# A change to a kernel

A Trainium2 kernel in Tile. Each change is traced through the code before it is run; then its result is given, and at the end why.

## The inputs

From the reference program:

~~~python
D_MODEL = 1024
BATCH = 1
SEQ = 256
DEPTH = 1
DEC_BATCH = 1
DEC_SEQ = 256
PAST_LEN = 128
GRID_W = 64
N_MEM = 256
MLSTM_HEADS = 4
MLSTM_DH = D_MODEL // 8
MLSTM_W = MLSTM_HEADS * MLSTM_DH
MLSTM_CHUNK = 128
ATTN_DH = 128
ATTN_HEADS = D_MODEL // ATTN_DH
KV_HEADS = 2
ATTN_GROUP = ATTN_HEADS // KV_HEADS
ATTN_W = ATTN_HEADS * ATTN_DH
Q_BLOCK = 128
ROPE_AXIS_DIM = ATTN_DH // 2
ROPE_THETA = 10000.0
MEM_HEADS = 4
MEM_DH = 128
MEM_W = MEM_HEADS * MEM_DH
N_BRANCH = 3
D_FF = ((8 * D_MODEL // 3 + 127) // 128) * 128
CONV_W = 3
DEEPNORM_ALPHA = (2.0 * DEPTH) ** 0.25
DEEPNORM_BETA = (8.0 * DEPTH) ** -0.25
LN_EPS = 1e-5
IN_SPLITS = (MLSTM_W, MLSTM_W, MLSTM_W, MLSTM_W, 4 * MLSTM_HEADS,
             ATTN_W, KV_HEADS * ATTN_DH, KV_HEADS * ATTN_DH, MEM_W, N_BRANCH * D_MODEL)
IN_W = sum(IN_SPLITS)
kernel_name = "hybrid_mlstm_gqa_mem_encoder"
~~~

The reference program's inputs, by name, type and shape:

~~~text
x_prompt: float32 [1, 256, 1024]
x_sample: float32 [1, 256, 1024]
mem_prompt: float32 [1, 256, 1024]
mem_sample: float32 [1, 256, 1024]
ln_in_g: float32 [1024]
ln_in_b: float32 [1024]
w_in: float32 [1, 1024, 7184]
mlstm_gate_bias: float32 [1, 16]
mlstm_conv_w: float32 [1, 3, 1024]
mlstm_conv_b: float32 [1, 1024]
mlstm_norm_g: float32 [1, 512]
attn_q_norm_g: float32 [1, 128]
attn_k_norm_g: float32 [1, 128]
w_mem_kv: float32 [1, 1024, 1024]
w_branch_mlstm: float32 [1, 512, 1024]
w_branch_attn: float32 [1, 1024, 1024]
w_branch_mem: float32 [1, 512, 1024]
w_out: float32 [1, 1024, 1024]
ln1_g: float32 [1, 1024]
ln1_b: float32 [1, 1024]
w_ffn_up: float32 [1, 1024, 5632]
ffn_conv_w: float32 [1, 3, 5632]
ffn_conv_b: float32 [1, 5632]
w_ffn_down: float32 [1, 2816, 1024]
ln2_g: float32 [1, 1024]
ln2_b: float32 [1, 1024]
~~~

## The kernel

This version passes the check below. Parts that the changes do not touch are left out, as marked.

~~~python
import math
from collections import deque
from contextlib import ExitStack
import numpy as np
import concourse.bass as bass
import concourse.tile as tile
from concourse import mybir
from concourse.masks import make_identity
from concourse._compat import with_exitstack
F32 = mybir.dt.float32
F32R = mybir.dt.float32r
AF = mybir.ActivationFunctionType
ALU = mybir.AluOpType
AX = mybir.AxisListType
P = 128
D = 1024
KT = D // P
T = 256
NT = 512
NTT = NT // P
HM = 4
# ... lines 22 to 24 left out
DFF = 2816
NF = DFF // P
EPS = 1e-5
ALPHA = 2.0 ** 0.25
SCALE = DH ** -0.5
# ... lines 30 to 43 stand in the diff
        self.pd = pool("pd", 4, space=bass.MemoryType.PSUM)
        self.pa = pool("pa", 4, space=bass.MemoryType.PSUM)
        self.dram = pool("dram", 1, space=bass.MemoryType.DRAM)
        self.jobs = []
        self.side = deque()
    def a(self, name, dtype=F32):
        return self.acts.tile([P, 512], dtype, tag="a", name=name)
    def ps(self, name, dense=False):
        if dense:
            return self.pd.tile([P, 512], F32, tag="pd", name=name)
        return self.pa.tile([P, 512], F32, tag="pa", name=name)
    def sm(self, shape, tag, bufs=2):
        return self.small.tile(shape, F32, tag=tag, name=tag, bufs=bufs)
    def split(self, src, name, scale=None):
        nc = self.nc
        hi, lo = self.a(f"{name}h", F32R), self.a(f"{name}l", F32R)
        n = src.free_size()
        h, l = hi[:, :n], lo[:, :n]
        if scale is None:
            nc.scalar.copy(h, src)
            nc.vector.tensor_tensor(l, src, h.bitcast(F32), op=ALU.subtract)
        else:
            nc.scalar.activation(h, src, AF.Copy, scale=scale)
            nc.vector.scalar_tensor_tensor(
# ... lines 68 to 74 stand in the diff
        nc.sync.dma_start(
            raw[:, :n].rearrange("p (k c) -> p k c", k=nk),
            w[k0 * P : (k0 + nk) * P, c0 : c0 + ncol].rearrange("(k p) c -> p k c", p=P),
# ... lines 78 to 85 stand in the diff
            out, in_, self.mhalf.to_broadcast(list(in_.shape)), op=ALU.pow
        )
    def mm3(self, ps, lh, ll, rh, rl, first, last):
        mm = self.nc.tensor.matmul
        mm(ps, lh, rh, start=first, stop=False)
        mm(ps, lh, rl, start=False, stop=False)
        mm(ps, ll, rh, start=False, stop=last)
    def stat(self, chunk, sub, x, evac, name, k0=0):
        def run():
            wh, wl = chunk()
            ps = self.ps(name, dense=True)
            nk = wh.shape[1]
            c = slice(sub * P, sub * P + P)
            for k in range(nk):
                xh, xl = x[k0 + k]
                self.mm3(ps, wh[:, k, c], wl[:, k, c], xh, xl, k == 0, k == nk - 1)
# ... lines 102 to 129 stand in the diff
                    ts = slice(t * P, t * P + P)
                    for kk in range(2):
                        k = 2 * c + kk
                        xh, xl = x[k]
                        mm = self.nc.tensor.matmul
                        o = box[t][:, :ncol]
                        mm(o, xh[:, ts], wh[:, kk, :], start=(k == 0), stop=False)
                        mm(o, xh[:, ts], wl[:, kk, :], start=False, stop=False)
# ... lines 138 to 146 stand in the diff
    def add_flush(self):
        self.jobs.append((None, self.flush))
    def run_jobs(self):
# ... lines 150 to 165 stand in the diff
        make_identity(nc, self.ident)
        self.anti = cst.tile([P, P], F32, name="anti")
        nc.gpsimd.memset(self.anti, 0.0)
        nc.gpsimd.affine_select(
# ... lines 170 to 177 stand in the diff
        for sgn in (1, -1):
            m = cst.tile([P, P], F32, name=f"mask{sgn}")
            nc.gpsimd.memset(m, 0.0)
            nc.gpsimd.affine_select(
                out=m, in_=m, compare_op=ALU.is_ge, fill=NEG,
                base=0, pattern=[[sgn, P]], channel_multiplier=-sgn,
            )
            self.mask.append(m)
    def late_constants(self):
        nc, io, cst = self.nc, self.io, self.cst
        rows = self.a("rows")[:56, :].rearrange("p (j c) -> p j c", j=4)
        nc.vector.memset(rows, 0.0)
        for j in range(3):
            nc.sync.dma_start(rows[0:44, j, :], io["ffn_conv_w"][0, j].rearrange("(f p) -> f p", p=P))
            nc.sync.dma_start(rows[44:52, j, :], io["mlstm_conv_w"][0, j].rearrange("(f p) -> f p", p=P))
        nc.sync.dma_start(rows[0:44, 3, :], io["ffn_conv_b"][0].rearrange("(f p) -> f p", p=P))
        nc.sync.dma_start(rows[44:52, 3, :], io["mlstm_conv_b"][0].rearrange("(f p) -> f p", p=P))
        nc.sync.dma_start(rows[52:56, 0, :], io["mlstm_norm_g"][0].rearrange("(f p) -> f p", p=P))
        ps = self.ps("colp")
        for j in range(4):
            nc.tensor.transpose(ps[:, j * 56 : j * 56 + 56], rows[:, j, :], self.ident[:56, :56])
        self.col = cst.tile([P, 4, 56], F32, name="col")
# ... lines 200 to 207 left out
        for which, nm in (("q", "attn_q_norm_g"), ("k", "attn_k_norm_g")):
# ... lines 209 to 219 left out
    def gains(self, g, b):
        out = []
        for v in (g, b):
            v = v[0] if len(v.shape) == 2 else v
            t = [self.a("gain") for _ in range(2)]
            for h in range(2):
                self.nc.sync.dma_start(t[h], v[h * 512 : h * 512 + 512].partition_broadcast(P))
            out.append(t)
        return out
    def layer_norm(self, y, gb):
        nc = self.nc
        st = self.sm([P, 2, 6], "lnst")
        for h in range(2):
            nc.vector.bn_stats(st[:, h, :], y[h])
        mv = self.sm([P, 2], "lnmv")
        nc.vector.bn_aggr(mv, st.rearrange("p a b -> p (a b)"))
        r = self.sm([P, 2], "lnr")
        nc.vector.tensor_scalar(r[:, 0:1], mv[:, 1:2], EPS, None, op0=ALU.add)
        self.rsqrt(r[:, 1:2], r[:, 0:1])
        for h in range(2):
            nc.vector.scalar_tensor_tensor(
                y[h], y[h], mv[:, 0:1], gb[0][h], op0=ALU.subtract, op1=ALU.mult
            )
            nc.vector.scalar_tensor_tensor(
                y[h], y[h], r[:, 1:2], gb[1][h], op0=ALU.mult, op1=ALU.add
            )
    def transposed(self, rows, name):
        out = []
        for f in range(KT):
            ps = self.ps(f"{name}p{f}")
            for t in range(NTT):
                nc_in = rows[t][f // 4][:, (f % 4) * P : (f % 4) * P + P]
# ... lines 252 to 270 stand in the diff
        q, prob, probT, o = {}, {}, {}, {}
        def scores(h, g):
            ps = self.ps(f"sc{h}{g}")
            kh, kl = kparts(h)
            qh, ql = q[h]
            ks = slice(g * T, g * T + T)
            for qt in range(2):
                qs = slice(g * T + qt * P, g * T + qt * P + P)
                self.mm3(ps[:, qt * T : qt * T + T], qh[:, qs], ql[:, qs], kh[:, ks], kl[:, ks], True, True)
            s3 = ps.rearrange("p (a b) -> p a b", a=2)
            nm = self.sm([P, 2], "nmax", 4)
            nc.vector.tensor_reduce(nm, s3, axis=AX.X, op=ALU.max, negate=True)
            p = self.a("prob")
            rs = self.sm([P, 2], "rsum", 4)
            for qt in range(2):
                nc.scalar.activation(
                    p[:, qt * T : qt * T + T], s3[:, qt, :], AF.Exp,
                    bias=nm[:, qt : qt + 1], accum_out=rs[:, qt : qt + 1],
# ... lines 289 to 316 left out
        steps = []
        n = len(units)
        for i in range(-1, n + 2):
            def f(i=i):
                if i + 1 < n and units[i + 1][1] == 0:
                    q[units[i + 1][0]] = qparts(units[i + 1][0])
                if i >= 2:
                    values(*units[i - 2])
                if 0 <= i - 1 < n:
                    turn(*units[i - 1])
                if 0 <= i < n:
                    scores(*units[i])
# ... lines 329 to 331 left out
        def f(i, ps):
            nc = self.nc
            w = [self.col[:, j, 44 + i : 45 + i] for j in range(4)]
            y = self.a("mcv")
            self.conv(y, ps, w)
            th = self.a("mth")
            nc.scalar.activation(th, y, AF.Tanh, scale=0.5)
            o = self.a(f"mqk{i}")
            nc.vector.scalar_tensor_tensor(o, th, 1.0, y, op0=ALU.add, op1=ALU.mult)
            out[i] = o
        return f
    def conv(self, y, ps, w):
        nc = self.nc
        nc.scalar.activation(y, ps, AF.Identity, bias=w[3], scale=w[1])
        y3 = y.rearrange("p (g t) -> p g t", g=2)
        p3 = ps.rearrange("p (g t) -> p g t", g=2)
# ... lines 348 to 350 left out
        nc.vector.scalar_tensor_tensor(
            y3[:, :, 0 : T - 1], p3[:, :, 1:T], w[2], y3[:, :, 0 : T - 1], op0=ALU.mult, op1=ALU.add
        )
    def mlstm_inputs(self):
        nc = self.nc
        self.vx = []
        for t in range(NTT):
            v = self.vpool.tile([P, HM, DH + 1], F32, name=f"vx{t}")
            nc.gpsimd.memset(v[:, :, DH : DH + 1], 1.0)
            self.vx.append(v)
        self.oT = {}
        self.gates = {}
    def ev_vog(self, b):
        def f(t, ps):
            nc = self.nc
            vx = self.vx[t]
            if b == 0:
                nc.scalar.copy(vx[:, 0:3, 0:DH], ps[:, 0:384].rearrange("p (h d) -> p h d", h=3))
                return
            if b == 1:
                nc.scalar.copy(vx[:, 3, 0:DH], ps[:, 0:P])
                self.oT[t] = self.a(f"oT{t}")
# ... lines 373 to 379 stand in the diff
                    g[:, d, :, 4 * d : 4 * d + 4],
                    ps[:, 312 + 8 * d : 320 + 8 * d].rearrange("p (y h) -> p y h", y=2),
                    self.gbias[:, 8 * d : 8 * d + 8].rearrange("p (y h) -> p y h", y=2),
                    op=ALU.add,
                )
            self.gates[t] = g
        return f
    def mlstm_steps(self, qk, hT):
        nc = self.nc
# ... lines 389 to 410 stand in the diff
            nc.vector.scalar_tensor_tensor(lf, fp, 0.0, e, op0=ALU.min, op1=ALU.subtract)
            bl, c, cm = tile8("m_bl"), tile8("m_c"), tile8("m_cm")
            nc.vector.tensor_tensor_scan(bl, keep, lf, 0.0, op0=ALU.mult, op1=ALU.add)
            nc.vector.tensor_tensor(c, li, bl, op=ALU.subtract)
            nc.vector.tensor_tensor_scan(cm, drop, c, 0.0, op0=ALU.add, op1=ALU.max)
            v4 = lambda t: t.rearrange("p (g c i) -> p g c i", g=2, c=2)
            blv, cv, cmv = v4(bl), v4(c), v4(cm)
            cx = self.cst.tile([8, 2], F32, name="m_cx")
            mp = self.cst.tile([8, 2], F32, name="m_mp")
            nc.vector.tensor_scalar(cx, cmv[:, :, 0, P - 1], 0.0, None, op0=ALU.max)
            nc.vector.tensor_tensor(mp, blv[:, :, 0, P - 1], cx, op=ALU.add)
            M = tile8("m_M")
            Mv = v4(M)
            nc.vector.tensor_scalar(Mv[:, :, 0, :], cmv[:, :, 0, :], 0.0, None, op0=ALU.max)
            wt = tile8("m_wt")
            wv = v4(wt)
            for g in range(2):
                nc.vector.tensor_scalar(Mv[:, g, 1, :], cmv[:, g, 1, :], mp[:, g : g + 1], None, op0=ALU.max)
                nc.vector.tensor_scalar(wv[:, g, 0, :], cv[:, g, 0, :], cx[:, g : g + 1], None, op0=ALU.subtract)
                nc.vector.tensor_scalar(
                    wv[:, g, 1, :], Mv[:, g, 1, :], mp[:, g : g + 1], -1.0, op0=ALU.subtract, op1=ALU.mult
                )
            nc.scalar.activation(wt, wt, AF.Exp)
            fl, nM = tile8("m_fl"), e
            nc.vector.tensor_tensor(fl, bl, M, op=ALU.add)
            nc.scalar.activation(fl, fl, AF.Exp, scale=-1.0)
            nc.vector.tensor_scalar(nM, M, -1.0, None, op0=ALU.mult)
            ps = self.ps("colsT")
            for i, q in enumerate((c, wt, fl, nM)):
                for ch in range(4):
                    j = i * 4 + ch
                    nc.tensor.transpose(ps[:, j * 8 : j * 8 + 8], q[:, ch * P : ch * P + P], self.ident[:8, :8])
            cols = self.cst.tile([P, 4, 4, 8], F32, name="m_cols")
            nc.scalar.copy(cols.rearrange("p a b c -> p (a b c)"), ps[:, 0:128])
            ps2 = self.ps("colsB")
            flip = self.cst.tile([P, 16, 4], F32, name="m_flip")
            nc.vector.tensor_copy(flip, cols.rearrange("p a b c -> p (a b) c")[:, :, 4:8])
            nc.tensor.matmul(ps2[:, 0:64], self.anti, flip.rearrange("p a b -> p (a b)"), start=True, stop=True)
# ... lines 449 to 459 stand in the diff
                ps = self.ps(f"kn{t}")
                for h in range(HM):
                    nc.tensor.transpose(ps[:, h * P : h * P + P], qk[4 + h][:, t * P : t * P + P], self.ident)
                kw = self.a("kw")
                w = colq(1, d, t)
                for h in range(HM):
                    nc.vector.tensor_scalar(
                        kw[:, h * P : h * P + P], ps[:, h * P : h * P + P], w[:, h : h + 1], SCALE * 0.25,
                        op0=ALU.mult, op1=ALU.mult,
                    )
                C = self.vpool.tile([P, HM, DH + 1], F32, tag="C", name=f"C{g}{d}", bufs=2)
                for hp in range(2):
# ... lines 472 to 478 left out
                    nc.scalar.copy(
                        C[:, 2 * hp : 2 * hp + 2, :], pc[:, 0:258].rearrange("p (h d) -> p h d", h=2)
                    )
                S["C", g, d] = C
# ... lines 483 to 507 stand in the diff
                ps = self.ps(f"st{t}")
                for h in range(HM):
                    nc.tensor.matmul(
                        ps[:, h * P : h * P + P], qk[4 + h][:, t * P : t * P + P], qk[h][:, t * P : t * P + P],
                        start=True, stop=True,
                    )
                for d in range(2):
                    p = S["p", t, d]
                    nc.vector.scalar_tensor_tensor(p, ps, SCALE * 0.25, p, op0=ALU.mult, op1=ALU.mult)
            return f
        def out(t, h):
            g, c = t // 2, t % 2
            ds = 0 if c == 1 else 1
            def f():
                ps = self.ps(f"num{t}{h}")
                for d in range(2):
                    nc.tensor.matmul(
                        ps[:, d * 129 : d * 129 + 129], S["p", t, d][:, h * P : h * P + P], self.vx[t][:, h, :],
                        start=True, stop=True,
                    )
                nc.tensor.matmul(
                    ps[:, 258:387], qk[h][:, t * P : t * P + P], S["C", g, ds][:, h, :], start=True, stop=True
# ... lines 530 to 542 left out
                hs = S["h", t][:, h * P : h * P + P]
# ... lines 544 to 548 left out
        def norm(t):
            def f():
                hm = S["h", t]
                mv = self.sm([P, HM, 2], "hmv")
                for h in range(HM):
                    st = self.sm([P, 6], "hst", 4)
                    nc.vector.bn_stats(st, hm[:, h * P : h * P + P])
                    nc.vector.bn_aggr(mv[:, h, :], st)
                r = self.sm([P, HM], "hr")
                nc.vector.tensor_scalar(r, mv[:, :, 1], EPS, None, op0=ALU.add)
                self.rsqrt(r, r)
                for h in range(HM):
                    nc.vector.tensor_scalar(
                        hm[:, h * P : h * P + P], hm[:, h * P : h * P + P], mv[:, h, 0:1], r[:, h : h + 1],
                        op0=ALU.subtract, op1=ALU.mult,
                    )
                nc.vector.scalar_tensor_tensor(hm, self.oT[t], 1.0, hm, op0=ALU.add, op1=ALU.mult)
            return f
        def turn(h):
            def f():
                ps = self.ps(f"hmT{h}")
                for t in range(NTT):
                    nc.tensor.transpose(
                        ps[:, t * P : t * P + P], S["h", t][:, h * P : h * P + P], self.ident
# ... lines 573 to 584 stand in the diff
        def f(t, ps):
            nc = self.nc
            x = self.a("rx")
            nc.scalar.copy(x, ps)
            for col, nh, which, sink, (mul, add) in parts:
                n = nh * P
                xs = x[:, col : col + n]
                if which is None:
                    sink(t, xs)
                    continue
                def step(xs=xs, n=n, nh=nh, which=which, sink=sink, mul=mul, add=add):
                    x3 = xs.rearrange("p (h d) -> p h d", h=nh)
                    t1 = self.a("rt1")
                    t2 = self.a("rt2")
                    nc.scalar.activation(t1[:, :n], xs, AF.Square)
                    ss = self.sm([P, 4], "rss", 3)
                    nc.vector.tensor_reduce(
                        ss[:, :nh], t1[:, :n].rearrange("p (h d) -> p h d", h=nh), axis=AX.X, op=ALU.add
                    )
                    nc.vector.tensor_scalar(ss[:, :nh], ss[:, :nh], mul, add, op0=ALU.mult, op1=ALU.add)
                    self.rsqrt(ss[:, :nh], ss[:, :nh])
                    tb = self.rope[which][:, t % 2]
                    nc.vector.tensor_tensor(
                        t1[:, :n].rearrange("p (h d) -> p h d", h=nh), x3,
                        tb[:, 0, :].unsqueeze(1).to_broadcast([P, nh, P]), op=ALU.mult,
                    )
                    for s in range(2):
                        pick = lambda z, s: z.rearrange("p (h x s d) -> p h x s d", h=nh, x=2, s=2)[:, :, :, s, :]
                        tbs = tb[:, 1, :].rearrange("p (x s d) -> p x s d", x=2, s=2)[:, :, s, :]
                        nc.vector.tensor_tensor(
                            pick(t2[:, :n], s), pick(xs, 1 - s),
                            tbs.unsqueeze(1).to_broadcast([P, nh, 2, 32]), op=ALU.mult,
                        )
                    nc.vector.tensor_tensor(t1[:, :n], t1[:, :n], t2[:, :n], op=ALU.add)
                    for h in range(nh):
                        nc.vector.tensor_scalar(
                            t2[:, h * P : h * P + P], t1[:, h * P : h * P + P], ss[:, h : h + 1], None, op0=ALU.mult
                        )
                    sink(t, t2)
                self.side.append(step)
        return f
    def build(self):
# ... lines 627 to 660 stand in the diff
        def cross():
            self.side.extend(
                self.attend(
                    range(HC), lambda h: qcT.pop(h), lambda h: kcT[h],
                    lambda h, g, kt: [z[:, h * P : h * P + P] for z in vc[2 * g + kt]], hcT,
                )
            )
        self.add(cross)
# ... lines 669 to 674 left out
        def turned(key, h, name):
            ps = self.ps(f"rT{key}{h}")
            for t in range(NTT):
                nc.tensor.transpose(ps[:, t * P : t * P + P], qrot[key, t][:, h * P : h * P + P], self.ident)
            return self.split(ps, name)
        def v_sink(t, r):
            if t % 2 == 0:
                va[t // 2] = [self.a(f"va{t // 2}", F32R) for _ in range(2)]
            hi, lo = [z[:, (t % 2) * T : (t % 2) * T + T] for z in va[t // 2]]
# ... lines 684 to 709 left out
        def ev_branch(first, last):
            def f(i, ps):
                s = sig[i]
                if first:
                    merged[i] = self.a(f"mg{i}")
                    nc.vector.scalar_tensor_tensor(merged[i], s, 1.0, ps, op0=ALU.add, op1=ALU.mult)
                    return
                nc.vector.scalar_tensor_tensor(s, s, 1.0, ps, op0=ALU.add, op1=ALU.mult)
                nc.vector.tensor_tensor(merged[i], merged[i], s, op=ALU.add)
                if last:
                    merged[i] = self.split(merged[i], f"mgs{i}")
            return f
        def branch(n, w, hT, nk, first, last, name):
            a, b = [], []
            keep, self.jobs = self.jobs, a
            self.add_stat(w_in, C_G + n * D, KT, xT, ev_gate, f"g{name}")
            self.jobs = b
            self.add_stat(w, 0, KT, [LazyPair(hT, i) for i in range(nk)], ev_branch(first, last), f"b{name}")
            self.jobs = keep
            for p, q in zip(a, b):
                self.jobs += [p, q]
        branch(2, io["w_branch_mem"][0], hcT, HC, True, False, "c")
        qk = {}
        self.add(self.mlstm_inputs)
        self.add_stat(w_in, C_QK, 8, xT, self.ev_conv_silu(qk), "qk")
        for b, (c0, n) in enumerate(((C_V, 384), (C_V + 384, 328), (C_V + 712, 328))):
            self.add_nat(w_in, c0, n, xT, self.ev_vog(b), f"vog{b}")
        self.add_flush()
        self.add(lambda: self.side.extend(self.mlstm_steps(qk, hmT)))
        branch(1, io["w_branch_attn"][0], haT, HA, False, False, "a")
# ... lines 740 to 746 stand in the diff
        def load_y():
            for t in range(NTT):
                y[t] = []
                for h in range(2):
                    r = self.a(f"y{t}{h}")
                    nc.sync.dma_start(r, xd[t, h])
                    y[t].append(r)
            y["gb"] = self.gains(io["ln1_g"], io["ln1_b"])
        def residual(t, h, ps):
            nc.vector.scalar_tensor_tensor(y[t][h], y[t][h], ALPHA, ps, op0=ALU.mult, op1=ALU.add)
# ... lines 757 to 773 stand in the diff
                    mm(ps, xh[:, ts], wl[:, k % 2, :], start=False, stop=False)
# ... lines 775 to 782 stand in the diff
            def ev(i, ps):
                w = [self.col[:, j, which * NF + f : which * NF + f + 1] for j in range(4)]
                u = self.a("up")
                self.conv(u, ps, w)
                if which == 0:
                    nc.scalar.activation(u, u, AF.Gelu_apprx_tanh)
                    up[f] = u
                    return
                hf[f] = self.a(f"hf{f}")
# ... lines 792 to 798 stand in the diff
        acc = {}
        hs = {}
# ... lines 801 to 806 stand in the diff
            mm = nc.tensor.matmul
            mm(o, xh[:, ts], wh[:, 0, cs], start=(f == 0), stop=False)
            mm(o, xh[:, ts], wl[:, 0, cs], start=False, stop=False)
            mm(o, xl[:, ts], wh[:, 0, cs], start=False, stop=(f == NF - 1))
        dn = [self.chunk(w_dn, f, 1, 0, D) for f in range(NF)]
        def down(f):
            def run():
                if f == 0:
# ... lines 815 to 833 stand in the diff
                        down_mm(f, t, half, *parts[f])
                for half in range(2):
                    residual(t, half, acc[t, half])
                self.layer_norm(y[t], gb2)
                dst = io["out"][t // 2]
                for half in range(2):
                    nc.sync.dma_start(
# ... lines 841 to 850 stand in the diff
    def __iter__(self):
        return iter(self.d[self.i])
class LazyItem(LazyPair):
    pass
@with_exitstack
def encoder(ctx: ExitStack, tc: tile.TileContext, io):
    Encoder(ctx, tc, io).build()
_INS = [
    "x_prompt", "x_sample", "mem_prompt", "mem_sample", "ln_in_g", "ln_in_b", "w_in",
# ... lines 860 to 863 left out
def _rope_table():
    t = np.arange(T)
    inv = (10000.0 ** (-np.arange(0, 64, 2, dtype=np.float64) / 64)).astype(np.float32)
    out = np.zeros((T, 2, DH), np.float32)
    for axis, pos in enumerate((t // 64, t % 64)):
# ... lines 869 to 874 left out
def kernel(**inputs):
# ... lines 876 to 880 left out
    io = {
# ... lines 882 to 891 left out
~~~

## The check

Each version is built for the chip and then run in the instruction-level simulator with its race detector on. The run must end, and the outputs must be finite and agree with the reference within bounds. A version can fail by a data race, a semaphore race, a deadlock, NaN or inf, wrong values, a read of memory that it has not written, or a refusal by the build. The simulator fills memory that was never written with NaN and refuses most reads of bytes that still belong to an earlier tile. Tile gives a tile its slot at its first write; tiles of one tag take their slots in the order in which the code first writes them, while other ready work may be reordered; a deadlock over slots is found when the kernel is built.

## Change 1, to the kernel above

~~~diff
--- before.py
+++ after.py
@@ -30,14 +30,16 @@
 NEG = -1.0e30
 C_QK, C_V, C_QA, C_KV, C_QC, C_G = 0, 1024, 2064, 3088, 3600, 4112
 LOOKAHEAD = 3
+NW = 6
 NA = 58
+EARLY = 2
 class Encoder:
     def __init__(self, ctx, tc, io):
         self.tc, self.nc, self.io = tc, tc.nc, io
         pool = lambda name, bufs, **kw: ctx.enter_context(tc.tile_pool(name=name, bufs=bufs, **kw))
         self.cst = pool("cst", 1)
         self.wraw = pool("wraw", 4)
-        self.whl = pool("whl", 5)
+        self.whl = pool("whl", NW)
         self.acts = pool("acts", NA)
         self.vpool = pool("vpool", 1)
         self.small = pool("small", 2)
@@ -68,7 +70,7 @@
                 l, src, scale, h.bitcast(F32), op0=ALU.mult, op1=ALU.subtract
             )
         return hi, lo
-    def prep(self, w, k0, nk, c0, ncol):
+    def prep(self, w, k0, nk, c0, ncol, pieces=1):
         nc = self.nc
         n = nk * ncol
         raw = self.wraw.tile([P, 1024], F32, tag="raw", name="raw")
@@ -78,8 +80,10 @@
         )
         hi = self.whl.tile([P, 1024], F32R, tag="hi", name="whi")
         lo = self.whl.tile([P, 1024], F32R, tag="lo", name="wlo")
-        nc.scalar.copy(hi[:, :n], raw[:, :n])
-        nc.vector.tensor_tensor(lo[:, :n], raw[:, :n], hi[:, :n].bitcast(F32), op=ALU.subtract)
+        for i in range(pieces):
+            s = slice(i * n // pieces, (i + 1) * n // pieces)
+            nc.scalar.copy(hi[:, s], raw[:, s])
+            nc.vector.tensor_tensor(lo[:, s], raw[:, s], hi[:, s].bitcast(F32), op=ALU.subtract)
         return [t[:, :n].rearrange("p (k c) -> p k c", k=nk) for t in (hi, lo)]
     def rsqrt(self, out, in_):
         self.nc.gpsimd.tensor_tensor(
@@ -102,28 +106,21 @@
             evac(ps)
         return run
     def chunk(self, *args):
-        box = []
-        def make():
-            if not box:
-                box.append(self.prep(*args))
-        def get():
-            make()
-            return box[0]
-        return make, get
+        return Chunk(self, args)
     def add_stat(self, w, c0, ntile, x, evac, name):
         nk = len(x)
         per = max(1, 1024 // (nk * P))
         for i in range(ntile):
             if i % per == 0:
-                make, get = self.chunk(w, 0, nk, c0 + i * P, per * P)
-            self.jobs.append((make, self.stat(get, i % per, x, lambda p, i=i: evac(i, p), f"{name}{i}")))
+                ch = self.chunk(w, 0, nk, c0 + i * P, per * P)
+            self.jobs.append(([ch], self.stat(ch.get, i % per, x, lambda p, i=i: evac(i, p), f"{name}{i}")))
     def add_nat(self, w, c0, ncol, x, evac, name):
         nk = len(x)
         box = {}
         for c in range(nk // 2):
-            make, get = self.chunk(w, 2 * c, 2, c0, ncol)
-            def run(c=c, get=get):
-                wh, wl = get()
+            ch = self.chunk(w, 2 * c, 2, c0, ncol)
+            def run(c=c, ch=ch):
+                wh, wl = ch.get()
                 for t in range(NTT):
                     if c == 0:
                         box[t] = self.ps(f"{name}{t}", dense=True)
@@ -138,9 +135,9 @@
                         mm(o, xl[:, ts], wh[:, kk, :], start=False, stop=(k == nk - 1))
                     if c == nk // 2 - 1:
                         evac(t, box[t])
-            self.jobs.append((make, run))
+            self.jobs.append(([ch], run))
     def add(self, fn):
-        self.jobs.append((lambda: None, fn))
+        self.jobs.append(([], fn))
     def flush(self):
         while self.side:
             self.side.popleft()()
@@ -150,16 +147,27 @@
         jobs = self.jobs
         nxt = 0
         flushes = [i for i, j in enumerate(jobs) if j[0] is None] + [len(jobs)]
-        for i, (make, run) in enumerate(jobs):
+        last = {}
+        for i, (chunks, _) in enumerate(jobs):
+            for c in chunks or ():
+                last[id(c)] = i
+        live = lambda i: sum(1 for c in made if last[id(c)] >= i)
+        made = []
+        for i, (chunks, run) in enumerate(jobs):
             while nxt < len(jobs) and nxt <= i + LOOKAHEAD:
-                if jobs[nxt][0] is not None:
-                    jobs[nxt][0]()
+                new = [c for c in jobs[nxt][0] or () if c not in made]
+                if nxt > i and live(i) + len(new) > NW:
+                    break
+                for c in new:
+                    c.get()
+                    made.append(c)
                 nxt += 1
             run()
             left = next(f for f in flushes if f >= i) - i
             for _ in range(-(-len(self.side) // max(1, left))):
                 if self.side:
                     self.side.popleft()()
+        self.jobs = []
     def constants(self):
         nc, io, cst = self.nc, self.io, self.cst
         self.ident = cst.tile([P, P], F32, name="ident")
@@ -170,8 +178,6 @@
             out=self.anti, in_=self.anti, compare_op=ALU.not_equal, fill=1.0,
             base=-(P - 1), pattern=[[1, P]], channel_multiplier=1,
         )
-        self.ones = cst.tile([P, P], F32, name="ones")
-        nc.vector.memset(self.ones, 1.0)
         self.mhalf = cst.tile([P, 1], F32, name="mhalf")
         nc.vector.memset(self.mhalf, -0.5)
         self.mask = []
@@ -252,19 +258,33 @@
                 self.nc.tensor.transpose(ps[:, t * P : t * P + P], nc_in, self.ident)
             out.append(self.split(ps, f"{name}{f}"))
         return out
-    def load_rows(self, a, b, name):
-        rows = []
-        for t in range(NTT):
-            src = (a if t < 2 else b)[0]
-            r = []
-            for h in range(2):
-                x = self.a(f"{name}{t}{h}")
-                self.nc.sync.dma_start(
-                    x, src[(t % 2) * P : (t % 2) * P + P, h * 512 : h * 512 + 512]
-                )
-                r.append(x)
-            rows.append(r)
-        return rows
+    def load_row(self, pair, t, name):
+        r = []
+        for h in range(2):
+            x = self.a(f"{name}{t}{h}")
+            self.nc.sync.dma_start(
+                x, pair[t // 2][0, (t % 2) * P : (t % 2) * P + P, h * 512 : h * 512 + 512]
+            )
+            r.append(x)
+        return r
+    def turn_part(self, rows, ts, out, name):
+        nc = self.nc
+        n = len(ts) * P
+        per = 512 // n
+        cs = slice(ts[0] * P, ts[0] * P + n)
+        for f0 in range(0, KT, per):
+            ps = self.ps(f"{name}p{f0}")
+            for j in range(per):
+                f = f0 + j
+                for i, t in enumerate(ts):
+                    src = rows[t][f // 4][:, (f % 4) * P : (f % 4) * P + P]
+                    nc.tensor.transpose(ps[:, j * n + i * P : j * n + i * P + P], src, self.ident)
+            for j in range(per):
+                if f0 + j not in out:
+                    out[f0 + j] = (self.a(f"{name}{f0 + j}h", F32R), self.a(f"{name}{f0 + j}l", F32R))
+                hi, lo = [z[:, cs] for z in out[f0 + j]]
+                nc.scalar.copy(hi, ps[:, j * n : j * n + n])
+                nc.vector.tensor_tensor(lo, ps[:, j * n : j * n + n], hi.bitcast(F32), op=ALU.subtract)
     def attend(self, heads, qparts, kparts, v, hT):
         nc = self.nc
         units = [(h, g) for h in heads for g in range(2)]
@@ -373,7 +393,7 @@
                 nc.scalar.activation(self.oT[t][:, 0:200], ps[:, P:328], AF.Tanh, scale=0.5)
                 return
             nc.scalar.activation(self.oT[t][:, 200:512], ps[:, 0:312], AF.Tanh, scale=0.5)
-            g = self.cst.tile([P, 2, 2, 8], F32, name=f"gate{t}")
+            g = self.cst.tile([P, 2, 2, 32], F32, name=f"gate{t}")
             nc.gpsimd.memset(g, 0.0)
             for d in range(2):
                 nc.vector.tensor_tensor(
@@ -389,22 +409,22 @@
         steps = []
         S = {}
         def rows():
-            r = []
-            for y in range(2):
-                ps = self.ps(f"rows{y}")
-                for g in range(2):
-                    for c in range(2):
-                        o = ps[0:8, (2 * g + c) * P : (2 * g + c + 1) * P]
-                        nc.tensor.matmul(o, self.gates[2 * g + c][:, 0, y, :], self.ident, start=True, stop=False)
-                        nc.tensor.matmul(o, self.gates[2 * g + 1 - c][:, 1, y, :], self.anti, start=False, stop=True)
-                r.append(ps[0:8, :])
-            li, fp = r
+            ps = self.ps("rows")
+            for g in range(2):
+                for c in range(2):
+                    o = ps[0:64, (2 * g + c) * P : (2 * g + c + 1) * P]
+                    fwd = self.gates[2 * g + c][:, 0].rearrange("p y h -> p (y h)")
+                    bwd = self.gates[2 * g + 1 - c][:, 1].rearrange("p y h -> p (y h)")
+                    nc.tensor.matmul(o, fwd, self.ident, start=True, stop=False)
+                    nc.tensor.matmul(o, bwd, self.anti, start=False, stop=True)
+            li = ps[0:8, :]
             tile8 = lambda n: self.a(n)[0:8, :]
             keep, drop = tile8("m_keep"), tile8("m_drop")
             for z, bulk, head in ((keep, 1.0, 0.0), (drop, 0.0, NEG)):
                 nc.gpsimd.memset(z, bulk)
                 nc.gpsimd.memset(z.rearrange("p (a b) -> p a b", a=4)[:, :, 0:1], head)
-            e, lf = tile8("m_e"), tile8("m_lf")
+            fp, e, lf = tile8("m_fp"), tile8("m_e"), tile8("m_lf")
+            nc.scalar.copy(fp, ps[32:40, :])
             nc.scalar.activation(e, fp, AF.Abs)
             nc.scalar.activation(e, e, AF.Exp, scale=-1.0)
             nc.scalar.activation(e, e, AF.Ln, bias=1.0)
@@ -449,11 +469,27 @@
             bcols = self.cst.tile([P, 4, 4, 4], F32, name="m_bcols")
             nc.scalar.copy(bcols.rearrange("p a b c -> p (a b c)"), ps2[:, 0:64])
             S["cols"], S["bcols"] = cols, bcols
+            nat = self.cst.tile([P, 4, 2, 4], F32, name="m_nat")
+            for t in range(NTT):
+                for d in range(2):
+                    nc.gpsimd.tensor_copy(nat[:, t, d, :], colq(3, d, t))
+            S["nat"] = nat
         def colq(q, d, t):
             if d == 0:
                 return S["cols"][:, q, t, 0:4]
             return S["bcols"][:, q, t ^ 1, :]
-        steps.append(rows)
+        def spread():
+            ps = self.ps("natT")
+            nc.tensor.transpose(ps[0:32, 0:P], S["nat"].rearrange("p a b c -> p (a b c)"), self.ident)
+            r = self.cst.tile([32, P], F32, name="m_natT")
+            nc.scalar.copy(r, ps[0:32, 0:P])
+            md = self.dram.tile([NTT, 2, 512], F32, name="md")
+            nc.sync.dma_start(md.rearrange("a b (h c) -> (a b h) c", h=HM), r)
+            for t in range(NTT):
+                for d in range(2):
+                    p = S["p", t, d] = self.a("pw")
+                    nc.sync.dma_start(p, md[t, d].partition_broadcast(P))
+        steps += [rows, spread]
         def state(g, d):
             t = 2 * g + d
             def f():
@@ -483,25 +519,16 @@
             return f
         def weights(t, d):
             def f():
-                dg = self.a("diag")
-                nm = colq(3, d, t)
-                for h in range(HM):
-                    nc.vector.tensor_scalar(
-                        dg[:, h * P : h * P + P], self.ident, nm[:, h : h + 1], None, op0=ALU.mult
-                    )
-                ps = self.ps(f"mb{t}{d}")
-                nc.tensor.matmul(ps, self.ones, dg, start=True, stop=True)
-                p = self.a("pw")
-                nc.vector.tensor_tensor(
-                    p.rearrange("p (h t) -> p h t", h=HM), ps.rearrange("p (h t) -> p h t", h=HM),
-                    self.mask[d].unsqueeze(1).to_broadcast([P, HM, P]), op=ALU.add,
+                p = S["p", t, d]
+                p3 = p.rearrange("p (h t) -> p h t", h=HM)
+                nc.gpsimd.tensor_tensor(
+                    p3, p3, self.mask[d].unsqueeze(1).to_broadcast([P, HM, P]), op=ALU.add
                 )
                 cc = colq(0, d, t)
                 for h in range(HM):
                     nc.scalar.activation(
                         p[:, h * P : h * P + P], p[:, h * P : h * P + P], AF.Exp, bias=cc[:, h : h + 1]
                     )
-                S["p", t, d] = p
             return f
         def qkt(t):
             def f():
@@ -573,12 +600,13 @@
                     )
                 hT[h] = self.split(ps, f"hm{h}", scale=self.ng[:, h : h + 1])
             return f
-        for g in range(2):
-            steps += [state(g, 0), state(g, 1)]
-            for t in (2 * g, 2 * g + 1):
+        steps += [state(g, d) for g in range(2) for d in range(2)]
+        for t in range(NTT + 1):
+            if t < NTT:
                 steps += [weights(t, 0), weights(t, 1), qkt(t)]
-                steps += [out(t, h) for h in range(HM)]
-                steps.append(norm(t))
+            if t > 0:
+                steps += [out(t - 1, h) for h in range(HM)]
+                steps.append(norm(t - 1))
         steps += [turn(h) for h in range(HM)]
         return steps
     def ev_rope(self, parts, eps_scale):
@@ -627,34 +655,73 @@
         nc, io = self.nc, self.io
         w_in, w_kv = io["w_in"][0], io["w_mem_kv"][0]
         self.constants()
-        mem = self.load_rows(io["mem_prompt"], io["mem_sample"], "mem")
-        first = [self.chunk(w_kv, 0, KT, i * P, P) for i in range(2)]
-        x = self.load_rows(io["x_prompt"], io["x_sample"], "x")
-        gb = self.gains(io["ln_in_g"], io["ln_in_b"])
-        memT = self.transposed(mem, "mT")
+        mems = (io["mem_prompt"], io["mem_sample"])
+        mem, memT, vchunk, vps = {}, {}, [], {}
+        def v_chunk():
+            vchunk.append(self.prep(w_kv, 2 * len(vchunk), 2, 512, 512, 2))
+        def v_part(t, cs):
+            if t not in vps:
+                vps[t] = self.ps(f"vc{t}", dense=True)
+            ts = slice(t * P, t * P + P)
+            for k in [2 * c + kk for c in cs for kk in range(2)]:
+                (xh, xl), (wh, wl) = memT[k], [z[:, k % 2, :] for z in vchunk[k // 2]]
+                mm = nc.tensor.matmul
+                mm(vps[t], xh[:, ts], wh, start=(k == 0), stop=False)
+                mm(vps[t], xh[:, ts], wl, start=False, stop=False)
+                mm(vps[t], xl[:, ts], wh, start=False, stop=(k == KT - 1))
+            if cs[-1] == 3:
+                vc[t] = self.split(vps[t], f"vc{t}")
         kcT, vc = {}, {}
+        mem[0] = self.load_row(mems, 0, "mem")
+        v_chunk()
+        self.turn_part(mem, [0], memT, "mT0")
+        v_chunk()
+        mem[1] = self.load_row(mems, 1, "mem")
+        v_part(0, [0])
+        v_part(0, [1])
+        v_chunk()
+        self.turn_part(mem, [1], memT, "mT1")
+        v_part(1, [0, 1])
+        v_chunk()
+        mem[2] = self.load_row(mems, 2, "mem")
+        v_part(0, [2, 3])
+        v_part(1, [2, 3])
+        mem[3] = self.load_row(mems, 3, "mem")
+        self.turn_part(mem, [2], memT, "mT2")
+        v_part(2, [0, 1, 2, 3])
+        self.turn_part(mem, [3], memT, "mT3")
+        v_part(3, [0, 1, 2, 3])
+        mem.clear()
+        memT = [memT[k] for k in range(KT)]
         def ev_split(out, name, scale=None):
             def f(i, ps):
                 out[i] = self.split(ps, f"{name}{i}", scale)
             return f
-        xT = []
+        xs = (io["x_prompt"], io["x_sample"])
+        x, xT = {}, {}
         xd = self.dram.tile([NTT, 2, P, 512], F32, name="xd")
         def x_norm(t):
-            def f():
-                self.layer_norm(x[t], gb)
-                for h in range(2):
-                    nc.sync.dma_start(xd[t, h], x[t][h])
-            return f
+            self.layer_norm(x[t], gb)
+            for h in range(2):
+                nc.sync.dma_start(xd[t, h], x[t][h])
         self.add_stat(w_kv, 0, HC, memT, ev_split(kcT, "kcT"), "kc")
-        self.add_nat(w_kv, 512, 512, memT, ev_split(vc, "vc"), "vc")
-        self.side.extend(x_norm(t) for t in range(NTT))
+        for i, ((ch,), _) in enumerate(self.jobs[:3]):
+            ch.get()
+            x[i] = self.load_row(xs, i, "x")
+            if i == 0:
+                gb = self.gains(io["ln_in_g"], io["ln_in_b"])
+        x[3] = self.load_row(xs, 3, "x")
+        norms = [(0,), (1, 2), (3,), ()]
+        for i, (_, run) in enumerate(self.jobs):
+            for t in norms[i]:
+                x_norm(t)
+            if i == 3:
+                self.turn_part(x, range(NTT), xT, "xT")
+            run()
+        self.jobs = []
+        x.clear()
+        xT = [xT[k] for k in range(KT)]
         self.side.append(self.late_constants)
-        def x_turn():
-            xT.extend(self.transposed(x, "xT"))
-        self.side.append(x_turn)
-        self.add_flush()
-        self.run_jobs()
-        self.jobs = []
         qcT = {}
         hcT, haT, hmT = {}, {}, {}
         self.add_stat(w_in, C_QC, HC, xT, ev_split(qcT, "qcT", SCALE), "qc")
@@ -740,7 +807,6 @@
         self.add_flush()
         branch(0, io["w_branch_mlstm"][0], hmT, HM, False, True, "m")
         self.run_jobs()
-        self.jobs = []
         w_out = io["w_out"][0]
         mT = [merged[i] for i in range(KT)]
         y = {}
@@ -757,17 +823,14 @@
         self.add(load_y)
         self.add_nat(w_out, 0, 512, mT, lambda t, ps: residual(t, 0, ps), "o0")
         half = [self.chunk(w_out, 2 * c, 2, 512, 512) for c in range(4)]
-        for c in range(4):
-            self.jobs.append((half[c][0], (lambda: None) if c < 3 else None))
         w_up = io["w_ffn_up"][0]
-        x2T = []
-        def second_half():
-            parts = [g() for _, g in half]
-            for t in range(NTT):
+        x2T = {}
+        def second_half(t):
+            def f():
                 ps = self.ps(f"o1{t}", dense=True)
                 ts = slice(t * P, t * P + P)
                 for k in range(KT):
-                    wh, wl = parts[k // 2]
+                    wh, wl = half[k // 2].get()
                     xh, xl = mT[k]
                     mm = nc.tensor.matmul
                     mm(ps, xh[:, ts], wh[:, k % 2, :], start=(k == 0), stop=False)
@@ -775,8 +838,11 @@
                     mm(ps, xl[:, ts], wh[:, k % 2, :], start=False, stop=(k == KT - 1))
                 residual(t, 1, ps)
                 self.layer_norm(y[t], y["gb"])
-            x2T.extend(self.transposed([y[t] for t in range(NTT)], "x2T"))
-        self.jobs[-1] = (half[3][0], second_half)
+                if t == 2:
+                    self.turn_part(y, [0, 1], x2T, "x2T")
+            return f
+        for c in range(4):
+            self.jobs.append((half, second_half(c)))
         hf = {}
         up = {}
         def ev_up(f, which):
@@ -792,7 +858,28 @@
                 nc.vector.tensor_tensor(hf[f], up[f], u, op=ALU.mult)
             return ev
         xs = [LazyItem(x2T, k) for k in range(KT)]
-        for f in range(NF):
+        early = [(f, which) for f in range(EARLY) for which in range(2)]
+        eps = {}
+        for g in range(2):
+            for f, which in early:
+                if g == 0:
+                    eps[f, which, "w"] = self.chunk(w_up, 0, KT, which * DFF + f * P, P)
+                ch = eps[f, which, "w"]
+                def run(g=g, f=f, which=which, ch=ch):
+                    if g == 0:
+                        eps[f, which] = self.ps(f"ue{f}{which}", dense=True)
+                    elif (f, which) == early[0]:
+                        self.turn_part(y, [2, 3], x2T, "x2T")
+                    ps = eps[f, which]
+                    wh, wl = ch.get()
+                    gs = slice(g * T, g * T + T)
+                    for k in range(KT):
+                        xh, xl = x2T[k]
+                        self.mm3(ps[:, gs], wh[:, k], wl[:, k], xh[:, gs], xl[:, gs], k == 0, k == KT - 1)
+                    if g == 1:
+                        ev_up(f, which)(0, ps)
+                self.jobs.append(([ch], run))
+        for f in range(EARLY, NF):
             self.add_stat(w_up, f * P, 1, xs, ev_up(f, 0), f"ua{f}")
             self.add_stat(w_up, DFF + f * P, 1, xs, ev_up(f, 1), f"ub{f}")
         w_dn = io["w_ffn_down"][0]
@@ -801,6 +888,8 @@
         z = {}
         TAIL = 4
         def down_mm(f, t, half, wh, wl):
+            if f not in hs:
+                hs[f] = self.split(hf[f], f"hs{f}")
             xh, xl = hs[f]
             ts, cs = slice(t * P, t * P + P), slice(half * 512, half * 512 + 512)
             o = acc[t, half]
@@ -815,19 +904,14 @@
                     for t in range(NTT):
                         for half in range(2):
                             acc[t, half] = self.ps(f"dn{t}{half}", dense=(t >= 2))
-                wh, wl = dn[f][1]()
+                wh, wl = dn[f].get()
                 for t in range(NTT):
                     for half in range(2):
                         down_mm(f, t, half, wh, wl)
             return run
-        def down_prep(f):
-            def make():
-                dn[f][0]()
-                hs[f] = self.split(hf[f], f"hs{f}")
-            return make
         def tail():
             gb2 = self.gains(io["ln2_g"], io["ln2_b"])
-            parts = {f: dn[f][1]() for f in range(NF - TAIL, NF)}
+            parts = {f: dn[f].get() for f in range(NF - TAIL, NF)}
             for t in range(NTT):
                 for half in range(2):
                     for f in range(NF - TAIL, NF):
@@ -841,10 +925,16 @@
                         dst[0, (t % 2) * P : (t % 2) * P + P, half * 512 : half * 512 + 512], y[t][half]
                     )
         for f in range(NF - TAIL):
-            self.jobs.append((down_prep(f), down(f)))
-        for f in range(NF - TAIL, NF):
-            self.jobs.append((down_prep(f), tail if f == NF - 1 else (lambda: None)))
+            self.jobs.append(([dn[f]], down(f)))
+        self.jobs.append((dn[NF - TAIL :], tail))
         self.run_jobs()
+class Chunk:
+    def __init__(self, enc, args):
+        self.enc, self.args, self.parts = enc, args, None
+    def get(self):
+        if self.parts is None:
+            self.parts = self.enc.prep(*self.args)
+        return self.parts
 class LazyPair:
     def __init__(self, d, i):
         self.d, self.i = d, i
~~~

### Trace

1. Hunks in order.
- `NW = 6`, `whl` 5 to 6 slots per tag; `EARLY = 2`.
- `prep` gains `pieces`; `Chunk` replaces make/get; `run_jobs` caps prefetch by `live(i) + len(new) > NW`.
- `ones` removed; `load_row`, `turn_part` added (tags pa, a).
- Gate tile `[P,2,2,32]`; `rows` uses one pa tile, `ps[0:64]`, copies `ps[32:40]`.
- New `nat`, `spread` (DRAM `md`, eight `pw` tiles); `weights` on GpSimd; mLSTM steps reordered.
- `build` prologue: hand-ordered V projection, K jobs, x norms.
- `second_half` per t; early up-projection in token halves (pd); down splits at first use; one tail job.

2. SBUF. `whl` has two tags of 4 KiB, so one more slot adds 8192 B. Gates grow 4 × (512 − 128) = 1536 B. `nat` is 128 B, `m_natT` 512 B, `ones` frees 512 B. Net growth is 9856 B.
Known totals: acts 58 × 2048 = 118784, wraw 16384, whl 49152, sum 184320. vpool: `vx` 4 × 2064 plus `C` 2 × 2064 is about 12.4 KiB. cst: ident, anti and two masks 2048, col 896, gates 2048, cols/flip/bcols 1024, nat and natT 640, about 6.7 KiB. That gives about 199 KiB.
The rope tables and part of the small pool are in lines left out. By their printed use the tables are two of `[P,2,2,128]` fp32, 4 KiB. The Trainium skill, SBUF — State Buffer, gives about 208 KiB usable. The estimate is near 203 KiB plus small tiles; the exact total cannot be formed. A refusal for space stays possible, unproven.

3. `prep` with `pieces=2`, n = 1024: slices 0:512 and 512:1024 match kk = 0 and 1. Both are written in hi and lo before use.

4. Prologue, whl. Four V chunks take 4 of 6 slots. `v_part(0,[0])` reads k = 0,1 at tokens 0:128, and `turn_part(mem,[0])` wrote those (n = 128, per = 4, f0 = 0, 4). `v_part(1,[0,1])` follows `turn_part [1]`. Chunks 2 and 3 are made before `v_part(0,[2,3])`.
`vc` is bound at `kcT, vc = {}, {}` before the first call. vps holds up to 4 pd tiles, one group per bank, `start` at k = 0 only. K chunks 0 to 2 are chunks 5 to 7; chunk 7 waits for V chunk 0, whose last reader `v_part(3,...)` is written earlier. The wait resolves.

5. Prologue, x. `self.jobs` holds 4 K jobs (per = 1). `gb` is a local of `build`, set at i = 0, read by `x_norm` later. All four norms precede `turn_part(x, range(4))` at i = 3 (n = 512, per = 1).
Tag a at that point: memT 16, vc 8, kcT 6, x 8, gb 4 (free after norms), xT 16, total 58 with gb. mem rows are released. Without gb it is 54, and kcT[3] adds 2, giving 56 ≤ 58. memT frees after job 3, so no slot cycle arises.

6. `rows`. The gate writes are `g[:, d, :, 4d:4d+4]`, the rest is memset 0. `fwd` is `[P,64]`: y = 0 in columns 0:8, y = 1 in columns 32:40. So `li = ps[0:8]` and `fp = ps[32:40]`.
Each group's two matmuls are adjacent and finish before the next `start=True` in that bank. The copy reads from partition 32, a quadrant start, into partitions 0:8 on ScalarE; whether the builder limits such a shift, the Trainium skill does not say. After it, the Vector ops have their SBUF inputs at partition 0. `c = li − bl` has a single PSUM input.

7. `spread`. `nat[:, t, d, :]` holds nM with token on partition. The transpose gives row t·8 + d·4 + h. `md` as `(a b h) c` has the same order, so `md[t,d]` is head-major, 4 × 128. The removed `ones @ diag` gave p[k, h·128 + j] = nm[j, h], which is the same value.
`md` is a pool tile like `xd`, so its write and read are tracked. `md` and `xd` have different names, so different tags. GpSimd reads only SBUF (`cols`, `bcols`, `p`, `mask`). `colq` needs S["cols"], set just above. The removed block held a PE matmul and one pa tile, and `qkt` still follows both `weights`.

8. Tag a during mLSTM. Eight `pw` are now live at once. Live: xT 16, merged 8, haT 16, qk 8, oT 4, total 52.
Is 52 + 8 = 60 over 58? Side steps drain during the `branch(1)` jobs: 16 jobs, 2+4+12+20+4 = 42 steps, about 3 per run. The `extend` job itself pops rows, spread and state(0,0) right after it runs. haT is read by every b-job, and xT by branch 0 later.
`rows` takes keep, drop, fp, e, lf, bl, c, cm, M, wt, fl. These are 11 tiles, several dying early; the passing version had 10 of them, so its peak was managed there with the same 52.
Whether haT is complete depends on lines 684 to 709, left out, but `add_flush` precedes, so the attention steps have run. haT has HA = 8 heads, 2 tiles each, which gives 16.
qk: read by state and `qkt`/`out`, all written after spread. oT: read in `norm`. merged: read in branch 1 and 0. pw: read in `out`. All these readers need further tiles written after the eight pw, or come after them.
Which could free without a new slot? pw(t) frees only after `out(t,h)`, which needs `C` from state, which needs `kw`, a tag-a tile written after all eight pw. haT frees only after the last b-job, which needs `sig` tiles, presumably tag a, written later still. qk[h] frees after `out`. So 52 + 8 = 60 > 58, and only 6 pw can get slots.

9. Recheck of 52. Is xT live? `branch(0,...)` reads it via `add_stat(w_in, C_G + n*D, KT, xT, ...)`; its gate tiles come after. merged is 8 from `ev_branch(first)`. oT is 4 and qk is 8 (`mqk{i}`). hT lines are left out; if haT is a split pair per head, as `LazyPair` and `xh, xl` show, it is 16, unless two heads share tiles, which 512 tokens per tile rule out.
The b-job for output tile 0 needs no new a tile except `sig[0]`; haT needs all eight. With `sig` in tag a after pw, no holder releases. qk[4..7] free after `qkt`, but state reads them too, into PSUM then `kw`; the transposes of state(0,0) to (1,1) hold four pa banks awaiting `kw`, and `qkt` needs a fifth. The cycle closes.

10. Remaining places. The `second_half` jobs hold 4 chunks and `live` caps at 6. The early jobs use 4 pd tiles, and the g = 1 group starts after g = 0 ends, keeping its data. The x2T halves are written before reading. The tail makes 4 chunks at most beside 2 live.

11. Weighing. The tag-a count at `spread` reaches 60 against `NA = 58`, independent of schedule, provided `sig` or `kw` lie behind pw; `kw` does by printed lines. The `sig` tag is unseen and could open an escape through haT. Space refusal ranks second. Forecast: the build finds a slot deadlock at the `pw` tiles.

Verdict before the run: it deadlocks (chance of passing: 30 in 100).

### Result

The version deadlocked.

~~~text
DeadlockException: Deadlock detected!
Tile pw_3589 (needed by I-3590, InstDMACopy from kernel.py::491) is waiting for a slot of tag 'a' of pool 'acts' (bufs=58); all of that tag's slots are held by att0h_2254, att0l_2255, att1h_2383, att1l_2384, att2h_2537, att2l_2538, att3h_2691, att3l_2692, att4h_2845, att4l_2846, att5h_2994, att5l_2995, att6h_3121, att6l_3122, att7h_3240, att7l_3241, mg0_1654, mg1_1738, mg2_1816, mg3_1900, mg4_1978, mg5_2050, mg6_2117, mg7_2237, mqk0_2366, mqk1_2449, mqk2_2520, mqk3_2603, mqk4_2674, mqk5_2757, mqk6_2828, mqk7_2911, oT0_3317, oT1_3326, oT2_3335, oT3_3344, pw_3577, pw_3579, pw_3581, pw_3583, pw_3 [cut]
Tile ga2_3887 (needed by I-3888, InstMatmult from kernel.py::94) is waiting for a slot of tag 'pd' of pool 'pd' (bufs=4); all of that tag's slots are held by ba0_3708, ba1_3808, ga0_3618, ga1_3758.
Tile whi_4096 (needed by I-4098, InstTensorCopy from kernel.py::85) is waiting for a slot of tag 'hi' of pool 'whl' (bufs=6); all of that tag's slots are held by whi_3704, whi_3754, whi_3804, whi_3883, whi_3957, whi_4018.
Tile raw_4325 (needed by I-4326, InstDMACopy from kernel.py::77) is waiting for a slot of tag 'raw' (without tag= or offset=, a tile's tag is its name) of pool 'wraw' (bufs=4); all of that tag's slots are held by raw_4094, raw_4153, raw_4198, raw_4262.
If the tiles on a line above must be live at the same time, raise bufs= for their tag or give some of them another tag.
  line 978, in kernel: with tile.TileContext(nc) as tc:
~~~

## Trying a fix

Step 8 found it: `pw_3589` is the seventh `pw` beside 52 held `a` tiles, the printed list being cut; the pd, hi and raw lines follow. `weights` must load its own row. Likewise four `state` steps precede any `out`, yet tag `C` has `bufs=2`; the second pair must follow `out(1, h)`.

~~~diff
--- before.py
+++ after.py
@@ -486,8 +486,5 @@
             md = self.dram.tile([NTT, 2, 512], F32, name="md")
             nc.sync.dma_start(md.rearrange("a b (h c) -> (a b h) c", h=HM), r)
-            for t in range(NTT):
-                for d in range(2):
-                    p = S["p", t, d] = self.a("pw")
-                    nc.sync.dma_start(p, md[t, d].partition_broadcast(P))
+            S["md"] = md
         steps += [rows, spread]
         def state(g, d):
@@ -520,5 +517,6 @@
         def weights(t, d):
             def f():
-                p = S["p", t, d]
+                p = S["p", t, d] = self.a("pw")
+                nc.sync.dma_start(p, S["md"][t, d].partition_broadcast(P))
                 p3 = p.rearrange("p (h t) -> p h t", h=HM)
                 nc.gpsimd.tensor_tensor(
@@ -601,6 +599,8 @@
                 hT[h] = self.split(ps, f"hm{h}", scale=self.ng[:, h : h + 1])
             return f
-        steps += [state(g, d) for g in range(2) for d in range(2)]
+        steps += [state(0, d) for d in range(2)]
         for t in range(NTT + 1):
+            if t == 3:
+                steps += [state(1, d) for d in range(2)]
             if t < NTT:
                 steps += [weights(t, 0), weights(t, 1), qkt(t)]
~~~

At most four `pw` are now live. With 52 others and one further `h` tile the hard count is likely 57 of 58; each `norm` lets an `oT` go. Two `C` tiles suffice, since `out(1, h)` is written before `state(1, d)`. The risk is a second temporary of tag `a` in the left-out lines of `out`, or an unseen fault in the later feed-forward rewrite. SBUF use does not grow. A pass is somewhat more likely than not. Chance of passing: 66 in 100.

The patched version passed the check.

The pass confirms that the two moves together cure the deadlock and that the pools fit; the patched version was not run on a chip. "`weights` must load its own row" is too strong: a separate step loading two `pw` at a time would also bound them. "must follow `out(1, h)`" is unproven: no message names `C`, the hunk was not tested alone, and the `pc` lines are left out. Given up: the early issue of all eight broadcasts, and the early second `state` pair.

## Why change 1 failed

The check's rule decides: tiles of one tag are first written in code order, and a slot returns only after its tile's last reader, so it is a deadlock when all slots of a tag are held and no holder can release, directly or through other pools, without a later tile of that tag. Change 1 made `spread` write all eight `pw` ahead of every `kw`; beside 52 held tiles six fit, and the seventh waited. Before the change `weights(t, d)` made its own `pw` after the `state` steps of its group, and `out(t, h)` with the last reads of both `pw` of `t` came before any `weights` step of the next `t`.

On a chip. The build stops while the instructions are being ordered, so no program exists and nothing reaches a chip.

The trace in hindsight. Step 8 decided it, and step 9 confirmed the holders. The message and the pass bear the arithmetic out.

Step 2's "That gives about 199 KiB" is true. 184320 B is 180 KiB, plus vpool 12384 B and cst 6656 B gives 203360 B, about 198.6 KiB; the false figures are vpool's "about 12.4 KiB", which is 12.1 KiB, and cst's "about 6.7 KiB", which is 6.5 KiB. Its space doubt is settled by the patched version, which keeps every pool as large and builds.

Steps 8 and 9 rested on left-out lines for haT's 16 tiles and for the tag of `sig`. The message confirms the 16, and the blocked `pd` slots show no escape through haT. Step 8's reason that `out` needs `C` is loose: the matmuls that read `pw` do not read `C`. What holds them back is their `pa` tile, later in code order than those of the `state` steps, which need `kw`.

Step 9's picture of four `pa` banks held with `qkt` waiting for a fifth is not borne out: the message lists no wait on `pa`, likely because the `pc` tiles of `state(0, 0)` need `kw` and hold back every later `pa` tile. No step weighed four `C` tiles against that tag's two slots, and no run shows whether that wait alone would have stopped the build.

To carry over. When a change moves several tiles of a shared tag into one early loop, add them to every tile of that tag still live at that point and compare with `bufs`. Then check whether any holder can release without a tile of the same tag written later in the code.
